# Encoder layer: convolution and state-space mixers, top-4 expert MLP, final norm

A Trainium2 kernel in Tile, and a series of changes to it. Each change is traced through the code, then its result is given.

The kernel runs one encoder layer over 512 tokens of width 1024: a loop over `seq` feeds a convolution branch and a state-space branch, and their merged result passes through `w_o` and is added to x to give `x1`. `chain` stores `x1` in `y_d`, normalises it and routes each token to 4 of 32 experts. The loop over `chunks` loads expert weights by DMA into seven raw buffers, splits them on ScalarE and VectorE into F32R `hi` and `lo` tiles, and multiplies on TensorE into two-bank PSUM tiles tagged `gu0`, `gu1` and `dn`. `leave` scales each expert output, and `scatter` adds it to `y_d` with an accumulating indirect DMA; a last loop normalises `y_d` into `out`. The framework derives every semaphore wait and slot release from the tile accesses in code order.

## The inputs

The reference program's inputs, by name, type and shape:

~~~text
x: float32 [1, 512, 1024]
c: float32 [1, 1024]
ada_w: float32 [1, 1024, 6144]
ada_b: float32 [1, 6144]
norm_mix_g: float32 [1, 1024]
w_in: float32 [1, 1024, 9280]
conf_dw_w: float32 [1, 31, 1024]
conf_dw_b: float32 [1, 1024]
conf_ln_g: float32 [1, 1024]
conf_ln_b: float32 [1, 1024]
conf_out_w: float32 [1, 1024, 1024]
conf_out_b: float32 [1, 1024]
ssm_conv_w: float32 [1, 5, 3072]
ssm_conv_b: float32 [1, 3072]
dt_bias_f: float32 [1, 32]
dt_bias_b: float32 [1, 32]
a_log_f: float32 [1, 32]
a_log_b: float32 [1, 32]
ssm_d: float32 [1, 32]
ssm_norm_g: float32 [1, 2048]
ssm_out_w: float32 [1, 2048, 1024]
w_o: float32 [1, 1024, 1024]
norm_ffn_g: float32 [1, 1024]
router_w: float32 [1, 1024, 32]
router_b: float32 [1, 32]
w_gu: float32 [1, 32, 1024, 2048]
b_gu: float32 [1, 32, 2048]
w_down: float32 [1, 32, 1024, 1024]
b_down: float32 [1, 32, 1024]
final_ada_w: float32 [1024, 2048]
final_ada_b: float32 [2048]
final_norm_g: float32 [1024]
~~~

## The kernel

This version passes the check below. Parts that the changes do not touch are left out, as marked.

~~~python
import math
from contextlib import ExitStack
import concourse.bass as bass
import concourse.tile as tile
from concourse import mybir
from concourse._compat import with_exitstack
F32 = mybir.dt.float32
F32R = mybir.dt.float32r
BF16 = mybir.dt.bfloat16
I32 = mybir.dt.int32
U32 = mybir.dt.uint32
AF = mybir.ActivationFunctionType
ALU = mybir.AluOpType
PSUM = bass.MemoryType.PSUM
DRAM = bass.MemoryType.DRAM
P = 128
T = 512
NT = T // P
D = 1024
KT = D // P
HEADS = 32
HD = 64
NG = 4
HG = HEADS // NG
CONF_K = 31
SSM_K = 5
NE = 32
TOPK = 4
DFF = 1024
EPS = 1e-6
ALPHA = 1.702
LIMIT = 7.0
C_CONF_A, C_CONF_G, C_Z, C_XS, C_B, C_C, C_DT, C_GC, C_GS = (
    0, 1024, 2048, 4096, 6144, 6656, 7168, 7232, 8256)
@with_exitstack
def encoder_layer_kernel(ctx: ExitStack, tc: tile.TileContext, a, out):
    nc = tc.nc
    V, S, G, PE = nc.vector, nc.scalar, nc.gpsimd, nc.tensor
    const = ctx.enter_context(tc.tile_pool(name="const", bufs=1))
    dram = ctx.enter_context(tc.tile_pool(name="dram", bufs=1, space=DRAM))
    def rows_to_all(ap):
        n = ap.shape[-1]
        return bass.AP(tensor=ap.tensor, offset=ap.offset, ap=[[0, P], [1, n]])
    ones = const.tile([P, P], F32, name="ones")
    V.memset(ones, 1.0)
    ident = const.tile([P, P], F32, name="ident")
    upper = const.tile([P, P], F32, name="upper")
    lower = const.tile([P, P], F32, name="lower")
# ... lines 49 to 53 left out
    mhalf = const.tile([P, NT], F32, name="mhalf")
    V.memset(mhalf, -0.5)
    sel = const.tile([2 * HEADS, HEADS], F32R, name="sel")
    V.tensor_add(sel, ident[:2 * HEADS, :HEADS], ident[:2 * HEADS, HEADS:2 * HEADS])
    selw = const.tile([P, HEADS], F32, name="selw")
# ... lines 59 to 62 left out
    dconst = dense.enter_context(tc.tile_pool(name="dconst", bufs=1))
    onesd = dconst.tile([P, P], F32, name="onesd")
    V.memset(onesd, 1.0 / D)
    ps = dense.enter_context(tc.tile_pool(name="ps", bufs=1, space=PSUM, reuse_waits="tile"))
    wp = dense.enter_context(tc.tile_pool(name="wp", bufs=1, reuse_waits="tile"))
    sb = dense.enter_context(tc.tile_pool(name="sb", bufs=1, reuse_waits="tile"))
    sb1 = dense.enter_context(tc.tile_pool(name="sb1", bufs=1, reuse_waits="tile"))
    sb0 = start.enter_context(tc.tile_pool(name="sb0", bufs=1, reuse_waits="tile", side="right"))
    def bank(tag, name, shape=(P, T)):
        bufs = {"mm": 3, "arg": 1, "cv": 1, "ss": 3}[tag]
        return ps.tile(list(shape), F32, tag=tag, bufs=bufs, name=name)
    NWRAW, NWS = 2, 3
    nsplit = [0]
    def wload(src, dims, name):
        raw = wp.tile([P] + dims, F32, tag="raw", bufs=NWRAW, name=name + "_raw")
        nc.sync.dma_start(raw, src)
        return raw, dims, name
    def wsplit(loaded):
        raw, dims, name = loaded
        hi = wp.tile([P] + dims, F32R, tag="hi", bufs=NWS, name=name + "_hi")
        lo = wp.tile([P] + dims, F32R, tag="lo", bufs=NWS, name=name + "_lo")
        S.copy(hi, raw)
        nsplit[0] += 1
        (G if nsplit[0] % 2 == 0 else V).tensor_sub(lo, raw, hi.bitcast(F32))
        return hi, lo
    w_in = a["w_in"][0].rearrange("(k p) n -> p k n", p=P)
    w_so = a["ssm_out_w"][0].rearrange("(j k p) n -> p j k n", p=P, k=KT)
    w_co = a["conf_out_w"][0].rearrange("(k p) n -> p k n", p=P)
    def group_tiles(g):
        return ([("B", g), ("C", g)] + [("X", 4 * g + j) for j in range(4)] + [("Z", 4 * g + j) for j in range(4)])
    NTAPS, SSD_END, TAP0, NADA, ADA0, ADA1, ADA2, NSSD, SPLIT, SSD0, DTP = (
        5, 4, 0, (3, 1, 2), 5, 18, 50, 1.8, (6, 6, 4), 3, 2)
    conf_tiles = [(t, i) for i in range(KT) for t in ("a", "g")]
    def weave(x, y):
        out_, x, y = [], list(x), list(y)
        while x or y:
            if x:
                out_.append(x.pop(0))
            if y:
                out_.append(y.pop(0))
        return out_
    seq = group_tiles(0)
# ... lines 105 to 113 left out
    def src_of(t):
        kind, i = t
        if kind == "co":
            return w_co[:, :, i * P:(i + 1) * P], [KT, P]
        if kind in ("so", "sp"):
            return w_so[:, 0 if kind == "so" else 1, :, i * P:(i + 1) * P], [KT, P]
        if kind == "dt":
            return w_in[:, :, C_DT:C_DT + 2 * HEADS], [KT, 2 * HEADS]
        c0 = {"a": C_CONF_A, "g": C_CONF_G, "X": C_XS, "Z": C_Z, "B": C_B, "C": C_C, "gc": C_GC, "gs": C_GS}[kind]
        return w_in[:, :, c0 + i * P:c0 + (i + 1) * P], [KT, P]
    loaded, parts, halves, ypart, hpart = {}, {}, {}, {}, {}
    def do_load(n):
        if n < len(seq) and n not in loaded and n not in parts:
            src, dims = src_of(seq[n])
            loaded[n] = wload(src, dims, f"w{seq[n][0]}{seq[n][1]}")
    def do_split(n):
        if n < len(seq) and n not in parts:
            parts[n] = wsplit(loaded.pop(n))
    cin = sb0.tile([KT, P], F32, name="cin")
    nc.sync.dma_start(cin, a["c"][0].rearrange("(k p) -> k p", p=P))
    xt = sb0.tile([P, NT, D], F32, name="xt")
    ada_w, ada_b = a["ada_w"][0], a["ada_b"][0]
    prm0 = sb0.tile([3 * KT, P], F32, name="prm0")
# ... lines 137 to 141 left out
    for q in range(2):
        for h in range(2):
            for k in range(KT):
                raw = sb0.tile([P, T], F32, tag="araw", bufs=8, name=f"ada{q}{h}_{k}")
# ... lines 146 to 150 left out
    cact = sb0.tile([KT, P], F32, name="cact")
# ... lines 152 to 157 left out
    cT = const.tile([P, KT], F32, name="cT")
    V.tensor_copy(cT, pc[:, :KT])
    pm0 = dconst.tile([P, 3 * KT], F32, name="pm0")
    V.tensor_copy(pm0, pc[:, 32:56])
    V.tensor_scalar(pm0[:, 2 * KT:], pm0[:, 2 * KT:], 1.0, None, ALU.add)
    ssq = sb0.tile([P, NT], F32, name="ssq")
    rstd = sb0.tile([P, NT], F32, name="rstd")
    junk = sb0.tile([P, D], F32, name="junk")
# ... lines 166 to 172 left out
    for k in range(KT):
# ... lines 174 to 176 left out
        xT = sb0.tile([P, T], F32, name=f"xTs{k}")
# ... lines 178 to 181 left out
    uh = [sb.tile([P, T], F32R, tag="U", bufs=16, name=f"uh{k}") for k in range(KT)]
    ul = [sb.tile([P, T], F32R, tag="U", bufs=16, name=f"ul{k}") for k in range(KT)]
    KH = KT // 2
    def u_half(q):
        accs = [sb0.tile([P, T], F32, tag="acc", bufs=4, name=f"acc{q}{h}") for h in range(2)]
# ... lines 187 to 194 left out
        sh1 = const.tile([P, KH], F32, name=f"sh1{q}")
        sg1 = const.tile([P, KH], F32, name=f"sg1{q}")
# ... lines 197 to 226 left out
    prm1 = sb0.tile([NP1, D], F32, name="prm1")
# ... lines 228 to 230 left out
    prm2 = sb0.tile([6, 3072], F32, name="prm2")
    nc.gpsimd.dma_start(prm2[0:5, :], a["ssm_conv_w"][0])
    nc.gpsimd.dma_start(prm2[5:6, :], a["ssm_conv_b"][0][None, :])
    prm3 = sb0.tile([16, P], F32, name="prm3")
    nc.gpsimd.dma_start(prm3, a["ssm_norm_g"][0].rearrange("(k p) -> k p", p=P))
    dtb = dconst.tile([P, 2, HEADS], F32, name="dtb")
    alog = dconst.tile([P, 2, HEADS], F32, name="alog")
    drow = dconst.tile([P, HEADS], F32, name="drow")
# ... lines 239 to 243 left out
    c2 = dconst.tile([P, 24, 6], F32, name="c2")
# ... lines 245 to 248 left out
    ssm_ng = dconst.tile([P, 16], F32, name="ssm_ng")
    S.copy(ssm_ng, pp[:, 160:176])
    pp = bank("ss", "pp1")
    c1 = dconst.tile([P, KT, NP1], F32, name="c1")
# ... lines 253 to 259 left out
    sbs = mixer.enter_context(tc.tile_pool(name="sbs", bufs=1, reuse_waits="tile", side="right"))
    shared = {"th", "HC", "m1", "lnsum", "lnmu", "araw", "adacc"}
    HCB, DMB = 8, 3
    def w512(tag, bufs, name, dt_=F32):
        return (sb1 if tag in shared else sbs).tile([P, T], dt_, tag=tag, bufs=bufs, name=name)
    def small(name, tag=None):
        return sbs.tile([P, NT, 2, HEADS], F32, tag=tag or name, bufs=2 if tag else 1, name=name)
    def bc4(t):
        return t[:, None].to_broadcast([P, NT, 2, HEADS])
    aneg = sbs.tile([P, 2, HEADS], F32, name="aneg")
    dt, dta, cdec, eA, wst, ddt = (small(n) for n in ("dt", "dta", "cdec", "eA", "wst", "ddt"))
    rsrc = [sbs.tile([64, T], F32, name=f"rsrc{d}") for d in range(2)]
    rcol = [sbs.tile([P, T], F32R, name=f"rcol{d}") for d in range(2)]
    rrow = [[sbs.tile([P, 4, P], F32R, name=f"rrow{j}{d}") for d in range(2)] for j in range(2)]
# ... lines 274 to 325 left out
    def conv5(ps_in, ct):
        acc = w512("cv5", 2, f"v{ct}")
        S.activation(acc, ps_in, AF.Identity, scale=c2[:, ct, 2:3], bias=c2[:, ct, 5:6])
        for k in (0, 1, 3, 4):
            s = k - SSM_K // 2
            lo_, hi_ = max(0, -s), T - max(0, s)
            V.scalar_tensor_tensor(acc[:, lo_:hi_], ps_in[:, lo_ + s:hi_ + s], c2[:, ct, k:k + 1],
                                   acc[:, lo_:hi_], ALU.mult, ALU.add)
        return acc
    def silu2(dst, half):
        t = w512("th", 2, "th")
        S.activation(t, half, AF.Tanh)
        V.scalar_tensor_tensor(dst, t, 1.0, half, ALU.add, ALU.mult)
    def transposes(src, name):
        pt = bank("mm", name)
        for c in range(NT):
            PE.transpose(pt[:, c * P:(c + 1) * P], src[:, c * P:(c + 1) * P], ident)
        return pt, pt.rearrange("p (c n) -> p c n", c=NT)
    grp, gates, merged, tl = {}, {}, [], {}
    hcs, m1s = {}, {}
    m1_d = dram.tile([KT, P, T], F32, name="m1_d")
    gs_d = dram.tile([KT, P, T], F32, name="gs_d")
    ysT_d = dram.tile([16, P, T], F32, name="ysT_d")
    def group(g):
        if g not in grp:
            grp[g] = dict(
                bT=w512("bT", 2, f"bT{g}"), cT=w512("cT", 2, f"cT{g}"),
                btm=sbs.tile([P, NT, P], F32, tag="btm", bufs=2, name=f"btm{g}"),
                x=sbs.tile([P, NT, T], F32, tag="XZ", bufs=3, name=f"xtm{g}"))
        return grp[g]
    def post(t, pt):
# ... lines 357 to 382 left out
        elif kind == "Z":
# ... lines 384 to 387 left out
            if j == 0:
                g["z"] = sbs.tile([P, NT, T], F32, tag="XZ", bufs=3, name=f"z{i // 4}")
# ... lines 390 to 415 left out
        elif kind == "co":
# ... lines 417 to 421 left out
            h_, l_ = (tl["mg"].tile([P, T], F32R, tag="Y", bufs=16, name=f"m{j}{i}") for j in "hl")
# ... lines 423 to 426 left out
    def head8(t, c, d, h0):
        return t[:, c, d, h0:h0 + HG, None].to_broadcast([P, HG, HD])
    def v8(t):
        return t.rearrange("p (h e) -> p h e", h=HG)
    def ssd(g):
# ... lines 432 to 434 left out
        H = {}
        todo = [(0, 0), (1, 3), (0, 1), (1, 2), (0, 2), (1, 1)]
        prev = {0: None, 1: None}
        def weighted(d, c):
            xw = w512("xw", 2, f"xw{g}{d}{c}")
            G.tensor_mul(v8(xw), v8(xtm[:, c, :]), head8(wst, c, d, h0))
            return xw
# ... lines 442 to 462 left out
        def args(c, half):
# ... lines 464 to 477 left out
            dm = sbs.tile([P, 4, P], F32, tag="dm", bufs=DMB, name=f"dm{g}{c}{half}")
# ... lines 479 to 485 left out
        def begin(c):
# ... lines 487 to 489 left out
            cb = sbs.tile([P, P], F32, tag="cb", bufs=2, name=f"cb{g}{c}")
            S.copy(cb, pcb[:, :P])
            cbd = sbs.tile([P, 1], F32, tag="cbd", bufs=2, name=f"cbd{g}{c}")
            cbj = sbs.tile([P, P], F32, tag="cbj", bufs=1, name=f"cbj{g}{c}")
            V.scalar_tensor_tensor(cbj, cb, 1.0, ident, ALU.mult, ALU.mult, accum_out=cbd)
            deff = sbs.tile([P, HG], F32, tag="deff", bufs=2, name=f"deff{g}{c}")
# ... lines 496 to 509 left out
        def masked(dm, cb):
            G.tensor_mul(dm, dm, cb[:, None, :].to_broadcast([P, 4, P]))
        def product(c, half, dm, py):
            for i in range(4):
                h = 4 * half + i
                PE.matmul(py[:, h * HD:(h + 1) * HD], dm[:, i, :], xtm[:, c, h * HD:(h + 1) * HD],
                          start=True, stop=True)
        def gated(c, acc, py):
# ... lines 518 to 520 left out
            sq = sbs.tile([P, 1], F32, tag="sq", bufs=2, name=f"sq{g}{c}")
# ... lines 522 to 526 left out
        def out_(c, acc):
            cs = slice(c * P, (c + 1) * P)
            pt = bank("ss", f"yT{g}{c}")
            for j in range(4):
                PE.transpose(pt[:, j * P:(j + 1) * P], acc[:, j * P:(j + 1) * P], ident)
            yT = w512("yT", 1, f"yT{g}{c}")
            S.copy(yT, pt)
            nc.sync.dma_start(ysT_d[4 * g:4 * g + 4, :, cs].rearrange("k p t -> p k t"),
                              yT.rearrange("p (k t) -> p k t", k=4))
# ... lines 536 to 574 left out
    def conf_norm():
# ... lines 576 to 604 left out
        rs4 = sb1.tile([P, NT], F32, name="lnrs4")
# ... lines 606 to 617 left out
        for i in range(KT):
# ... lines 619 to 622 left out
            x1_, x2_ = (tl["hp"].tile([P, T], F32R, name=f"ht{j}{i}") for j in "hl")
# ... lines 624 to 627 left out
    ada_d = dram.tile([48, P], F32, name="ada_d")
    adac = sb1.tile([P, 48], F32, name="adac")
# ... lines 630 to 632 left out
        def columns(i, h, acc):
            pt = bank("ss", f"ada{i}{h}")
            for j in range(4):
                PE.matmul(pt[:, j:j + 1], acc[:, j * P:(j + 1) * P], ones[:, 0:1], start=True, stop=True)
            V.tensor_copy(adac[:, 8 * i + 4 * h:8 * i + 4 * h + 4], pt[:, 0:4])
# ... lines 638 to 674 left out
    def y_parts(k):
        yr = w512("araw", 3, f"yr{k}")
        nc.sync.dma_start(yr, ysT_d[k])
        if k < KT:
            h_, l_ = (tl["mg"].tile([P, T], F32R, tag="Y", bufs=16, name=f"y{j}{k}") for j in "hl")
        else:
            h_, l_ = (sb.tile([P, T], F32R, tag="U", bufs=16, name=f"y{j}{k}") for j in "hl")
        S.activation(h_, yr, AF.Copy, scale=ssm_ng[:, k:k + 1])
        V.scalar_tensor_tensor(l_, yr, ssm_ng[:, k:k + 1], h_.bitcast(F32), ALU.mult, ALU.subtract)
        ypart[k] = (h_, l_)
    def product_of(n):
        t = seq[n]
        if n in early:
            return product_part(n, range(KH, KT), early.pop(n))
        if t[0] == "sp":
            pt = halves.pop(t[1])
        else:
            pt = bank("mm", f"p{t[0]}{t[1]}")
        if t[0] == "so":
            halves[t[1]] = pt
        return product_part(n, range(KT), pt)
    def open_tail():
        tl["g2"] = tl["keep"].tile([P, D], F32, name="row_g2")
        tl["sc"] = sc = tl_stack.enter_context(tc.tile_pool(name="tlc", bufs=1, reuse_waits="tile", side="right"))
        for nm in ("g1", "gv", "sh2"):
            tl[nm] = sc.tile([P, D], F32, name="row_" + nm)
        for nm, i in (("g1", 0), ("sh2", 1), ("gv", 2), ("g2", 3)):
            nc.sync.dma_start(tl[nm], rows_to_all(ada_d[8 * i:8 * i + 8, :].rearrange("a b -> (a b)")))
        g_ = sc.tile([P, D], F32, tag="vtm", bufs=2, name="g_")
# ... lines 704 to 706 left out
    def open_router():
        sc = tl["sc"]
        rw = sc.tile([P, KT, NE], F32, name="rw")
        nc.sync.dma_start(rw, a["router_w"][0].rearrange("(k p) e -> p k e", p=P))
        rb = sc.tile([P, NE], F32, name="rb")
        nc.sync.dma_start(rb, rows_to_all(a["router_b"][0]))
        rr_ = sc.tile([3 * KT, P], F32, tag="rr", bufs=1, name="rrows")
# ... lines 714 to 717 left out
        rc = sc.tile([P, 3, KT], F32, name="rc")
# ... lines 719 to 728 left out
    WOE = 2
    def load_wo():
        k = len(wo_load)
        raw = wr.tile([P, D], F32, tag="wraw", bufs=3, name=f"wraw{k}")
        wo_load.append((nc.sync.dma_start(raw, a["w_o"][0, k * P:(k + 1) * P, :]), raw))
    def split_wo():
        k = len(wo)
        raw = wo_load[k][1]
        hi = (wr if k < WOE else wl).tile([P, D], F32R, name=f"woh{k}")
        lo = (wr if k < WOE else wl).tile([P, D], F32R, name=f"wol{k}")
        S.copy(hi, raw)
        V.tensor_sub(lo, raw, hi.bitcast(F32))
        wo.append((hi, lo))
# ... lines 742 to 749 left out
    def background(ntaps, nssd, nada=2):
        nonlocal conv_live
        for p_ in list(posts):
            if next(p_, "end") == "end":
                posts.remove(p_)
        for j, rate in enumerate((nssd, nada, ntaps)):
            credit[j] += rate
        if not ssds:
            credit[0] = 0.0
        while credit[0] >= 1.0 and ssds:
            credit[0] -= 1.0
            if next(ssds[0], "end") == "end":
                ssds.pop(0)
        while credit[1] >= 1.0:
            credit[1] -= 1.0
            if next(ada, "end") in ("end", False):
                credit[1] = 0.0
        while credit[2] >= 1.0 and conv_live:
            credit[2] -= 1.0
            r = next(conv, "end")
            if r == "end":
                conv_live = False
            if r is not True:
                credit[2] = 0.0
    def ada_rate(n):
        if "keep" in tl:
            return NADA[2] if "taps" in tl else 0
        return NADA[0] if ADA0 < n < ADA1 else NADA[1] if n > ADA2 else 0
    while n < len(seq):
        t = seq[n]
        if t == ("gs", SSD_END):
# ... lines 781 to 785 left out
            tl["keep"] = ctx.enter_context(tc.tile_pool(name="keep", bufs=1, reuse_waits="tile", side="right"))
            tl["mg"] = tl_mg.enter_context(tc.tile_pool(name="mg", bufs=1, reuse_waits="tile", side="right"))
            wr = tl_mg.enter_context(tc.tile_pool(name="wr", bufs=1, reuse_waits="tile", side="right"))
            tl["hp"] = tl_hp.enter_context(tc.tile_pool(name="hp", bufs=1, reuse_waits="tile", side="right"))
        if t[0] == "gs" and t[1] >= SSD_END:
            for k in range(KT):
                if k * (KT - SSD_END) // KT == t[1] - SSD_END:
# ... lines 793 to 828 left out
    NRAW, NEARLY, NHL, HK = 7, 6, 4, 2
    NS, ND, NSMALL, NOVR = 2, 2, 16, 24
    NB, HB, FIXED = NE + ND, P // 2, 100
    NLARGE = NE - NS - NSMALL
# ... lines 833 to 835 left out
    ovr = keep.tile([1, 2 * NOVR + 2], I32, name="ovr")
    osel = keep.tile([2 * NE, NOVR], F32R, name="osel")
    selb = keep.tile([2 * NE, NB], F32R, name="selb")
    expb = keep.tile([1, NB], I32, name="expb")
    w_0 = keep.tile([P, NS], F32, name="w_0")
    toks_0 = keep.tile([P, NS], I32, name="toks_0")
    w_b = keep.tile([P, NB], F32, name="w_b")
    toks_b = keep.tile([P, NB], I32, name="toks_b")
    iota_e = keep.tile([P, NE], F32, name="iota_e")
    moe = ExitStack()
    mw = moe.enter_context(tc.tile_pool(name="mw", bufs=1, reuse_waits="tile"))
    scp = moe.enter_context(tc.tile_pool(name="scp", bufs=1, reuse_waits="tile"))
    tlps, tlw = ExitStack(), ExitStack()
    ps = tlps.enter_context(tc.tile_pool(name="tlps", bufs=1, space=PSUM, reuse_waits="tile"))
    wl = tlw.enter_context(tc.tile_pool(name="wl", bufs=1, reuse_waits="tile"))
    def ob(name):
        return ps.tile([P, T], F32, tag="o", bufs=3, name=name)
    def wa_(name):
        return ps.tile([P, T], F32, tag="wa", bufs=4, name=name)
    def wo_product(tt, n, ks, pt):
        ts_, cs = slice(tt * P, (tt + 1) * P), slice(n * T, (n + 1) * T)
        for k in ks:
            l, r = [m[:, ts_] for m in merged[k]], wo[k]
            PE.matmul(pt, l[0], r[0][:, cs], start=(k == 0), stop=False)
            PE.matmul(pt, l[1], r[0][:, cs], start=False, stop=False)
            PE.matmul(pt, l[0], r[1][:, cs], start=False, stop=(k == KT - 1))
    def load_x(tt):
        x1.append(x1p.tile([P, D], F32, tag="x1", bufs=X1B, name=f"x1_{tt}"))
        nc.sync.dma_start(x1[tt], a["x"][0, tt * P:(tt + 1) * P, :])
# ... lines 865 to 873 left out
    x1p = tl_stack.enter_context(tc.tile_pool(name="x1p", bufs=1, reuse_waits="tile", side="right"))
    su = scp.tile([P, P], BF16, name="su")
    sub_ = scp.tile([P, P], F32, name="sub_")
    V.tensor_sub(sub_, upper, ident)
    V.tensor_copy(su, sub_)
    ones_b = scp.tile([P, P], BF16, name="ones_b")
    V.memset(ones_b, 1.0)
    G.iota(iota_e, pattern=[[1, NE]], base=0, channel_multiplier=0, allow_small_or_imprecise_dtypes=True)
    zero_c = scp.tile([P, 1], F32, name="zero_c")
    V.memset(zero_c, 0.0)
    iota_r = scp.tile([P, P], F32, name="iota_r")
    G.iota(iota_r, pattern=[[1, P]], base=0, channel_multiplier=0, allow_small_or_imprecise_dtypes=True)
    rpos = scp.tile([P, NB], F32, name="rpos")
    def put(places_, first):
        places_ = list(places_)
        step = places_[1] - places_[0] if len(places_) > 1 else 1
        G.iota(rpos[:, places_[0]:places_[-1] + 1:step], pattern=[[1, len(places_)]], base=first, channel_multiplier=0,
               allow_small_or_imprecise_dtypes=True)
# ... lines 892 to 900 left out
    NONE = 2 * T
    tok = scp.tile([P, NT], I32, name="tok")
    G.iota(tok, pattern=[[P, NT]], base=0, channel_multiplier=1)
    tokm = scp.tile([P, NT], F32, name="tokm")
    V.tensor_copy(tokm, tok)
    V.tensor_scalar(tokm, tokm, float(-NONE), None, ALU.add)
    tab_d = dram.tile([(T + HB) * NE, 2], I32, name="tab_d")
    v_d = dram.tile([T, D], F32, name="v_d")
    y_d = dram.tile([T, D], F32, name="y_d")
    for k in range(KT):
        if len(wo_load) < KT:
            load_wo()
        if len(wo) < KT:
            split_wo()
        for tt in range(2):
            for n in range(2):
                wo_product(tt, n, [k], was[tt][n])
        if k in (3, 5, 7):
            load_x(len(x1))
    open_router()
    ohb, ents, dests = [], [], []
    pslot = ps.tile([P, T], F32, tag="slot", bufs=1, name="pslot")
    zero_b = scp.tile([P, P], BF16, name="zero_b")
# ... lines 924 to 926 left out
    def chain(tt):
        ts_ = slice(tt * P, (tt + 1) * P)
        def st(name, n, dt_=F32, bufs=2):
            return (scp if bufs == NT else sc).tile([P] + (n if isinstance(n, list) else [n]), dt_, tag=name, bufs=bufs,
                                                    name=f"{name}{tt}")
        vT = st("vT", [KT, P], bufs=1)
        v = sc.tile([P, D], F32, tag="vtm", bufs=2, name=f"v{tt}")
# ... lines 934 to 959 left out
        V.tensor_add(sq, sq2[:, 0:1], sq2[:, 1:2])
        S.activation(sq, sq, AF.Copy, bias=EPS, scale=1.0 / D)
        G.tensor_tensor(sq, sq, mhalf[:, 0:1], ALU.pow)
        nc.sync.dma_start(y_d[ts_, :], x1[tt])
        c0, c1_ = slice(0, T), slice(T, D)
        S.activation(v[:, c0], x1[tt][:, c0], AF.Copy, scale=sq)
        G.tensor_mul(v[:, c0], v[:, c0], tl["gv"][:, c0])
        G.tensor_add(v[:, c0], v[:, c0], tl["sh2"][:, c0])
        V.scalar_tensor_tensor(v[:, c1_], x1[tt][:, c1_], sq, tl["gv"][:, c1_], ALU.mult, ALU.mult)
        V.tensor_add(v[:, c1_], v[:, c1_], tl["sh2"][:, c1_])
        vs.append(v)
        if tt < NT - 1:
            nc.sync.dma_start(v_d[ts_, :], v)
        yield
        lg, mx, ix, ixf = st("lg", NE), st("mx", 8), st("ix", 8, U32), st("ixf", TOPK)
# ... lines 975 to 1028 left out
    def go_on(tt, n):
        for _ in range(n):
            next(chains[tt])
# ... lines 1032 to 1044 left out
    def places():
        H = 2 * NE
        pplace = ps.tile([P, 2, T], F32, tag="dn", bufs=1, name="pplace")
        def pbk(name):
            return pplace[:, 1, :]
        work = ms.tile([P, D], F32, tag="hh", bufs=2, name="pwork")
        used = [360]
        def t1(name, n=1, rows_=H):
            used[0] += n
            return work[:rows_, used[0] - n:used[0]]
# ... lines 1055 to 1086 left out
        for s_ in slots:
            pst = pbk("pst")
            PE.transpose(pst[:H, 0:P], s_, ident)
            t_ = ms.tile([H, P], F32, tag="hl", bufs=2, name=f"slotsT{len(sT)}")
# ... lines 1091 to 1101 left out
        su64 = ms.tile([H, 2, NE], F32, tag="hh", bufs=2, name="su64")
# ... lines 1103 to 1141 left out
    def scatter_table():
        fill = ms.tile([P, (T + HB) * NE // P, 2], I32, tag="hy", bufs=3, name="fill")
        V.memset(fill[:, :, 0], NONE)
        V.memset(fill[:, :, 1], 0)
        nc.sync.dma_start(tab_d.rearrange("(p n) c -> p n c", p=P), fill)
        scats = []
        for tt in range(NT):
            for k in range(TOPK):
                scats.append(nc.gpsimd.indirect_dma_start(
                    out=tab_d, out_offset=bass.IndirectOffsetOnAxis(ap=dests[tt][:, k:k + 1], axis=0),
                    in_=ents[tt][:, k, :], in_offset=None))
        for n, s1 in enumerate(scats):
            for s2 in scats[:n]:
                tc.declare_no_dep(s1.ins, s2.ins, reason="rows of other assignments")
    ovr_d = dram.tile([2, NOVR], I32, name="ovr_d")
    regs = {}
    steps = [[p] + [NE + d for d in range(ND) if double_at[d] == p] for p in range(NE)]
    small = set(small_at) | set(range(NE, NB))
    def rows(b):
        return slice(0, HB if b in small else P)
    def expert(s):
        if s not in regs:
            regs[s] = nc.sync.value_load(expb[0:1, s:s + 1], min_val=0, max_val=NE - 1)
        return regs[s]
    def weights_of(s):
        if s < NS:
            return a["w_gu"][0, s], a["w_down"][0, s]
        e_ = expert(s)
        return (a["w_gu"][0][bass.ds(e_, 1)].rearrange("o p n -> (o p) n"),
                a["w_down"][0][bass.ds(e_, 1)].rearrange("o p n -> (o p) n"))
    chunks = []
    for s in range(NE + 1):
        if s < NE:
            chunks += [("gu", s, k) for k in range(KT)]
        if s > 0:
            chunks += [("dn", s - 1, k) for k in range(4)]
# ... lines 1178 to 1180 left out
    def m_load(n, dma=nc.sync):
        if n >= len(chunks):
            return
        kind, s, k = chunks[n]
        wg, wd = weights_of(s)
        j = n % NRAW
        raw = (mw if j < NEARLY else mw2).tile([P, 2 * DFF], F32, tag=f"raw{j}", bufs=1, name=f"mr{n}")
        double = len(steps[s]) == 2
        if kind == "gu" and not double:
            last_load[0] = dma.dma_start(raw, wg[k * P:(k + 1) * P, :])
        elif kind == "gu":
            n_, kp = divmod(k, 4)
            for kk in range(2):
                r = (2 * kp + kk) * P
                nc.sync.dma_start(raw[:, kk * D:(kk + 1) * D].rearrange("p (h c) -> p h c", h=2),
                                  wg[r:r + P, :].rearrange("p (h m) -> p h m", h=2)[:, :, n_ * T:(n_ + 1) * T])
        elif not double:
            last_load[0] = nc.sync.dma_start(raw.rearrange("p (k n) -> p k n", k=2),
                              wd[2 * k * P:2 * (k + 1) * P, :].rearrange("(k p) n -> p k n", p=P))
        else:
            n_, kq = divmod(k, 2)
            nc.sync.dma_start(raw.rearrange("p (k n) -> p k n", k=4),
                              wd[4 * kq * P:4 * (kq + 1) * P, n_ * T:(n_ + 1) * T].rearrange("(k p) n -> p k n", p=P))
        raws[n] = raw
    with tc.issue_after(wo_load[-1][0].ins):
        for n in range(NEARLY):
            m_load(n)
    ms = mw2 = None
    slot = {}
    def m_split(n):
        if n >= len(chunks):
            return
        raw = raws.pop(n)
        hi = mh.tile([P, 2 * DFF], F32R, tag="hi", bufs=NHL, name=f"mh{n}")
        lo = mh.tile([P, 2 * DFF], F32R, tag="lo", bufs=NHL, name=f"ml{n}")
        S.copy(hi, raw)
        V.tensor_sub(lo, raw, hi.bitcast(F32))
        hls[n] = (hi, lo)
    order = [b for st_ in steps for b in st_]
    def gather_block(b, w_, tok_, sel_):
        if b in order:
            x_ = xg[order.index(b) % 2]
        else:
            x_ = ms.tile([P, D], F32, tag="sg", bufs=1, name="xo")
            V.memset(x_, 0.0)
        r = rows(b)
        x_ = x_[r]
        gathered.append(nc.gpsimd.indirect_dma_start(
            out=x_, out_offset=None, in_=v_d, in_offset=bass.IndirectOffsetOnAxis(ap=tok_[r], axis=0),
            bounds_check=T - 1, oob_is_err=False))
        slot[b] = dict(w=w_[r], tok=tok_[r], sel=sel_, x=x_)
    def gather(s):
        if s >= NE:
            return
        for b in steps[s]:
            if b < NS:
                gather_block(b, w_0[:, b:b + 1], toks_0[:, b:b + 1], sel[:, b:b + 1])
            else:
                gather_block(b, w_b[:, b:b + 1], toks_b[:, b:b + 1], selb[:, b:b + 1])
    def two_parts(src, name, b, scale=None):
        n = HB if b in small else P
        pt = ps.tile([P, KT, P], F32, tag="tr", bufs=1, name="tr" + name)[:, :, :n]
        for k in range(KT):
            PE.transpose(pt[:, k, :], src[:, k * P:(k + 1) * P], ident[:n, :n])
        both = ms.tile([P, KT, P], F32R, tag=name + "h", bufs=2, name=name + "h")
        if b in small:
            hi, lo = both[:, :, :n], both[:, :, n:]
        else:
            hi, lo = both, ms.tile([P, KT, P], F32R, tag=name + "l", bufs=2, name=name + "l")
# ... lines 1250 to 1255 left out
        return both if b in small else hi, lo
    def x_parts(s):
        if s < NE:
            for b in steps[s]:
                if b in small:
                    slot[b]["fold"] = f_ = folds[small_at.index(b) % 2 if b < NE else 2]
                    G.tensor_copy(f_[:HB, :HB], selb[:, b:b + 1].bitcast(F32).to_broadcast([H2, HB]))
                slot[b]["xT"] = two_parts(slot[b]["x"], "x", b)
    SILU_LIMIT = ALPHA * LIMIT / (1.0 + math.exp(-ALPHA * LIMIT))
    def act(b, gate, up, c0, n):
        q, r = slot[b], rows(b)
        if "h" not in q:
            q["h"] = ms.tile([P, DFF], F32, tag="hy", bufs=3, name=f"h{b}")[r]
        sg = ms.tile([P, DFF], F32, tag="sg", bufs=1, name=f"sg{b}")[r, c0:c0 + n]
        h = q["h"][:, c0:c0 + n]
        S.activation(sg, gate[r], AF.Silu, scale=ALPHA)
        V.tensor_scalar(h, up[r], LIMIT + 1.0, 1.0 - LIMIT, ALU.min, ALU.max)
        V.scalar_tensor_tensor(h, sg, SILU_LIMIT, h, ALU.min, ALU.mult)
    def h_parts(blocks):
        for b in blocks:
            slot[b]["hT"] = two_parts(slot[b].pop("h"), "h", b, 1.0 / ALPHA)
    def leave(b, cols, pd):
        q, r = slot[b], rows(b)
        if "y" not in q:
            q["y"] = ms.tile([P, D], F32, tag="hy", bufs=3, name=f"y{b}")[r]
        V.scalar_tensor_tensor(q["y"][:, cols], pd[r], q["w"], tl["g2"][r, cols], ALU.mult, ALU.mult)
    def scatter(b):
        q = slot.pop(b)
        nc.gpsimd.indirect_dma_start(out=y_d, out_offset=bass.IndirectOffsetOnAxis(ap=q["tok"], axis=0),
                                     in_=q["y"], in_offset=None, bounds_check=T - 1, oob_is_err=False,
                                     compute_op=ALU.add)
    def bias(pt, b, tab, cols):
        PE.matmul(pt, slot[b]["sel"].to_broadcast([2 * NE, P]), tab[:2 * NE, cols], start=False, stop=True)
    def three3(pt, l, r, k, w, cols, first):
        PE.matmul(pt, l[:, k, :], w[0][:, cols], start=first, stop=False)
        PE.matmul(pt, r[:, k, :], w[0][:, cols], start=False, stop=False)
        PE.matmul(pt, l[:, k, :], w[1][:, cols], start=False, stop=False)
    def two2(pt, l, k, w, cols, first):
        PE.matmul(pt, l[:, k, :], w[0][:, cols], start=first, stop=False)
        PE.matmul(pt, l[:, k, :], w[1][:, cols], start=False, stop=(k == KT - 1))
    def lower(pt, tab):
        S.copy(tab[HB:], pt[HB:])
    def folded(pt, b, tab):
        PE.matmul(pt, slot[b]["fold"], tab, start=False, stop=True, skip_group_check=True)
    def banks(tag, b):
        return ps.tile([P, 2, T], F32, tag=tag, bufs=1, name=f"{tag}_{b}")
    def flat(pt):
        return pt.rearrange("p j n -> p (j n)")
    def parts(b, src, k, pt, w, cols, first):
        if b in small:
            two2(pt, slot[b][src][0], k, w, cols, first)
        else:
            three3(pt, *slot[b][src], k, w, cols, first)
    pend, late = {}, []
    def act_small(b, gate, up, cols):
        for (pt, c0, n), at in zip(((gate, 0, D), (up, D, D)) if cols is None else
                                   ((gate, cols.start, T), (up, D + cols.start, T)), range(2)):
            for j in range(n // T):
                folded(pt[:, j * T:(j + 1) * T], b, bgu[:, c0 + j * T:c0 + (j + 1) * T])
        act(b, gate, up, 0 if cols is None else cols.start, D if cols is None else T)
    def out_small(b, pt, cols, last):
        for c0 in range(cols.start, cols.stop, T):
            folded(pt[:, c0 - cols.start:c0 - cols.start + T], b, bdn[:, c0:c0 + T])
            leave(b, slice(c0, c0 + T), pt[:, c0 - cols.start:c0 - cols.start + T])
        if last:
            scatter(b)
    def m_product(n, kind, blocks, k):
        w = hls.pop(n)
        b = blocks[0]
        if kind == "gu" and len(blocks) == 1:
            if k == 0:
                pend["gu"] = [banks(f"gu{i}", b) for i in range(2)]
            gate, up = (flat(x) for x in pend["gu"])
            for j in range(4):
                cs, pt = slice(j * T, (j + 1) * T), pend["gu"][j // 2][:, j % 2, :]
                parts(b, "xT", k, pt, w, cs, k == 0)
                if k == KT - 1 and b not in small:
                    bias(pt, b, bgu, cs)
            if k == KT - 1:
                if b in small:
                    lower(gate, bgu[:, 0:D])
                    lower(up, bgu[:, D:])
                    late.append(lambda: act_small(b, gate, up, None))
                else:
                    act(b, gate, up, 0, D)
        elif kind == "gu":
            n_, kp = divmod(k, 4)
            if kp == 0:
                pend["gu"] = [banks(tag, b_) for tag, b_ in zip(("dn", "gu0") if n_ else ("gu0", "gu1"), blocks)]
            for kk in range(2):
                for i, b_ in enumerate(blocks):
                    for h in range(2):
                        cs = slice(kk * D + h * T, kk * D + (h + 1) * T)
                        parts(b_, "xT", 2 * kp + kk, pend["gu"][i][:, h, :], w, cs, kp == 0 and kk == 0)
            if kp == 3:
                cols = slice(n_ * T, (n_ + 1) * T)
                (g1_, u1_), (g2_, u2_) = ([x[:, h, :] for h in range(2)] for x in pend["gu"])
                for h, pt in enumerate((g1_, u1_)):
                    bias(pt, b, bgu, slice(h * D + n_ * T, h * D + (n_ + 1) * T))
                act(b, g1_, u1_, n_ * T, T)
                for h, pt in enumerate((g2_, u2_)):
                    lower(pt, bgu[:, h * D + n_ * T:h * D + (n_ + 1) * T])
                late.append(lambda: act_small(blocks[1], g2_, u2_, cols))
        elif len(blocks) == 1:
            if k == 0:
                pend["dn"] = banks("gu0" if b == NE - 1 else "dn", b)
            for kk in range(2):
                for j in range(2):
                    cs = slice(kk * D + j * T, kk * D + (j + 1) * T)
                    parts(b, "hT", 2 * k + kk, pend["dn"][:, j, :], w, cs, k == 0 and kk == 0)
            if k == 3:
                pt = flat(pend["dn"])
                if b in small:
                    lower(pt, bdn)
                    out_small(b, pt, slice(0, D), True)
                else:
                    for j in range(2):
                        cs = slice(j * T, (j + 1) * T)
                        bias(pt[:, cs], b, bdn, cs)
                        leave(b, cs, pt[:, cs])
                    scatter(b)
        else:
            n_, kq = divmod(k, 2)
            if kq == 0:
                pend["dn"] = banks("gu1" if n_ else "dn", b)
            for kk in range(4):
                for i, b_ in enumerate(blocks):
                    parts(b_, "hT", 4 * kq + kk, pend["dn"][:, i, :], w, slice(kk * T, (kk + 1) * T), kq == 0 and kk == 0)
            if kq == 1:
                cs, (p1_, p2_) = slice(n_ * T, (n_ + 1) * T), [pend["dn"][:, i, :] for i in range(2)]
                bias(p1_, b, bdn, cs)
                leave(b, cs, p1_)
                if n_:
                    scatter(b)
                lower(p2_, bdn[:, cs])
                late.append(lambda: out_small(blocks[1], p2_, cs, n_ == 1))
    tlw.close()
    mw2 = moe.enter_context(tc.tile_pool(name="mw2", bufs=1, reuse_waits="tile"))
    xgp = moe.enter_context(tc.tile_pool(name="xgp", bufs=1, reuse_waits="tile"))
    xg = [xgp.tile([P, D], F32, name=f"xg{j}") for j in range(2)]
    for x_ in xg:
        G.memset(x_, 0.0)
    for n in range(NEARLY, NRAW):
        m_load(n)
    with tc.issue_after(last_load[0].ins):
        nc.sync.dma_start(v_d[(NT - 1) * P:, :], vs[-1])
    gather(0)
    gather(1)
    tl_stack.close()
    tl_mg.close()
    mh = moe.enter_context(tc.tile_pool(name="mh", bufs=1, reuse_waits="tile"))
    ms = moe.enter_context(tc.tile_pool(name="ms", bufs=1, reuse_waits="tile"))
    slots12 = ms.tile([P, 4 * NE], F32, name="slots12")
# ... lines 1409 to 1411 left out
    ps = moe.enter_context(tc.tile_pool(name="mps", bufs=1, space=PSUM, reuse_waits="tile"))
# ... lines 1413 to 1420 left out
    bgu = ms.tile([P, 2 * DFF], F32R, name="bgu")
    bdn = ms.tile([P, D], F32R, name="bdn")
    folds = [ms.tile([P, P], F32R, name=f"fold{j}") for j in range(3)]
# ... lines 1424 to 1427 left out
    for b_, src, more in ((bgu[:H2, 0:D], a["b_gu"][0][:, 0:D], 0.0), (bgu[:H2, D:], a["b_gu"][0][:, D:], 1.0),
                          (bdn[:H2], a["b_down"][0], 0.0)):
        raw = ms.tile([H2, D], F32, tag="hy", bufs=3, name="braw")
        for j in range(2):
            nc.gpsimd.dma_start(raw[j * NE:(j + 1) * NE, :], src)
        biases.append((b_, raw, more))
    def bias_table(b_, raw, more):
        if more:
            V.tensor_scalar(raw, raw, more, None, ALU.add)
        S.copy(b_, raw)
        V.tensor_sub(b_[NE:], raw[NE:], b_[NE:].bitcast(F32))
    def final_rows():
        for x_, nm, i in zip(xg, ("shf", "gf"), (4, 5)):
            tl[nm] = x_
            nc.sync.dma_start(x_, rows_to_all(ada_d[8 * i:8 * i + 8, :].rearrange("a b -> (a b)")))
        tl["g_"] = ms.tile([P, D], F32, tag="hy", bufs=3, name="gfin")
        nc.sync.dma_start(tl["g_"], rows_to_all(a["final_norm_g"]))
    for n, (kind, s, k) in enumerate(chunks):
        if n:
            m_load(n + NRAW - 1)
        if n == len(chunks) - 4:
            with tc.issue_after(last_load[0].ins):
                final_rows()
        m_split(n + NHL - 1)
        now, late[:] = list(late), []
        m_product(n, kind, steps[s], k)
        for f_ in now:
            f_()
        if s == 0 and kind == "gu" and k < KT - 1:
            next(placing, None)
            if k >= KT - 1 - len(biases):
                bias_table(*biases[k - KT + 1 + len(biases)])
        if kind == "gu" and k == (4 if s == 0 else KT - 1):
            x_parts(s + 1)
        if kind == "gu" and k == KT - 1:
            gather(s + 2)
        if kind == "gu" and s == 1 and k == 3:
            h_parts(steps[0])
        if kind == "dn" and s + 1 < NE and k == (3 if steps[s + 1][-1] in small else HK):
            h_parts(steps[s + 1])
    V.scalar_tensor_tensor(tl["gf"], tl["gf"], 1.0, tl["g_"], ALU.add, ALU.mult)
    n_rest = nc.values_load(ovr[0:1, 2 * NOVR:2 * NOVR + 1], min_val=0, max_val=NOVR)
    n_any = nc.values_load(ovr[0:1, 2 * NOVR + 1:2 * NOVR + 2], min_val=0, max_val=1)
    with tc.For_i(0, n_any, 1):
        scatter_table()
    with tc.For_i(0, n_rest, 1) as b:
        er = ms.tile([1, 2], I32, tag="er", bufs=1, name="er")
        nc.sync.dma_start(er, ovr_d[:, bass.ds(b, 1)].rearrange("r o -> o r"))
        e_ = nc.sync.value_load(er[0:1, 0:1], min_val=0, max_val=NE - 1)
        r_ = nc.sync.value_load(er[0:1, 1:2], min_val=0, max_val=T - HB)
        os_ = ms.tile([2 * NE, 1], F32R, tag="os", bufs=1, name="os_")
        V.tensor_copy(os_, osel[:, bass.ds(b, 1)])
        t_ = ms.tile([P, 2], I32, tag="otab", bufs=1, name="otab")
# ... lines 1481 to 1486 left out
        gather_block(NB, t_[:, 1:2].bitcast(F32), t_[:, 0:1], os_)
        for n in range(base, min(base + NRAW, len(chunks))):
            m_load(n)
        slot[NB]["xT"] = two_parts(slot[NB]["x"], "x", NB)
        for n in range(NHL - 1):
            m_split(base + n)
        for n in range(base, len(chunks)):
            if n > base:
                m_load(n + NRAW - 1)
            m_split(n + NHL - 1)
            m_product(n, chunks[n][0], [NB], chunks[n][2])
            if n == base + KT - 1:
                h_parts([NB])
    fin = []
    for tt in range(NT):
        f12 = mw.tile([P, 2, D], F32, tag=f"raw{tt}", bufs=1, name=f"fin{tt}")
        f1, f2 = f12[:, 0, :], f12[:, 1, :]
        nc.sync.dma_start(f1, y_d[tt * P:(tt + 1) * P, :])
        sq = ms.tile([P, 1], F32, name=f"fsq{tt}")
        S.activation(f2, f1, AF.Square, accum_out=sq)
        S.activation(sq, sq, AF.Copy, bias=EPS, scale=1.0 / D)
        G.tensor_tensor(sq, sq, mhalf[:, 0:1], ALU.pow)
        V.scalar_tensor_tensor(f2, f1, sq, tl["gf"], ALU.mult, ALU.mult)
        fin.append(f2)
    for tt in range(NT):
        for n in range(2):
            cs = slice(n * T, (n + 1) * T)
            (G if tt == 0 else V).tensor_add(fin[tt][:, cs], fin[tt][:, cs], tl["shf"][:, cs])
        nc.sync.dma_start(out[0, tt * P:(tt + 1) * P, :], fin[tt])
    moe.close()
_INS = ['x', 'c', 'ada_w', 'ada_b', 'norm_mix_g', 'w_in', 'conf_dw_w', 'conf_dw_b', 'conf_ln_g', 'conf_ln_b', 'conf_out_w', 'conf_out_b', 'ssm_conv_w', 'ssm_conv_b', 'dt_bias_f', 'dt_bias_b', 'a_log_f', 'a_log_b', 'ssm_d', 'ssm_norm_g', 'ssm_out_w', 'w_o', 'norm_ffn_g', 'router_w', 'router_b', 'w_gu', 'b_gu', 'w_down', 'b_down', 'final_ada_w', 'final_ada_b', 'final_norm_g']
_OUTS = [((1, 512, 1024), 'float32')]
def kernel(**inputs):
# ... lines 1520 to 1526 left out
    for name in _INS:
# ... lines 1528 to 1531 left out
        args.append(nc.dram_tensor(f"in_{name}_dram", a.shape, _mybir.dt.from_np(a.dtype), kind="ExternalInput").ap())
    for i, (shape, dtype) in enumerate(_OUTS):
        dt = _mybir.dt.from_np(_np.dtype(dtype))
        args.append(nc.dram_tensor(f"out_{i}_dram", shape, dt, kind="ExternalOutput").ap())
# ... lines 1536 to 1541 left out
~~~

## The check

Each version is built for the chip and then run in the instruction-level simulator with its race detector on. The run must end, and the outputs must be finite and agree with the reference within bounds. A version can fail by a data race (a PSUM bank conflict among them), a semaphore race, a deadlock, NaN or inf, wrong values, a read of memory that it has not written, or a refusal by the build. The simulator fills memory that was never written with NaN and refuses most reads of bytes that still belong to an earlier tile. Tile gives a tile its slot at its first write; tiles of one tag take their slots in the order in which the code first writes them, while other ready work may be reordered; a deadlock over slots is found when the kernel is built.

## Change 1, to the kernel above

~~~diff
--- before.py
+++ after.py
@@ -1170,11 +1170,15 @@
         return (a["w_gu"][0][bass.ds(e_, 1)].rearrange("o p n -> (o p) n"),
                 a["w_down"][0][bass.ds(e_, 1)].rearrange("o p n -> (o p) n"))
     chunks = []
+    def mixed(s):
+        return 0 < s < NE - 1 and len(steps[s]) == len(steps[s - 1]) == 1
     for s in range(NE + 1):
-        if s < NE:
-            chunks += [("gu", s, k) for k in range(KT)]
-        if s > 0:
-            chunks += [("dn", s - 1, k) for k in range(4)]
+        gu_ = [("gu", s, k) for k in range(KT)] if s < NE else []
+        dn_ = [("dn", s - 1, k) for k in range(4)] if s > 0 else []
+        if mixed(s):
+            chunks += gu_[0:4] + dn_[0:1] + gu_[4:6] + dn_[1:2] + gu_[6:] + dn_[2:]
+        else:
+            chunks += gu_ + dn_
     raws, hls = {}, {}
     last_load = [None]
     gathered = []
~~~

For single-block neighbours, the change interleaves the four "dn" chunks of step s - 1 among the eight "gu" chunks of step s. Two things are to be checked: whether h_parts for each step still runs after act has filled its h and before its first "dn" product, and whether the "dn", "gu0" and "gu1" banks open at the same time hold separate sums.

In a mixed pass s the chunks run gu 0-3, dn 0, gu 4-5, dn 1, gu 6-7, dn 2, dn 3, the dn chunks belonging to step s - 1. A large block's `act` is issued at gu 7, and `h_parts(steps[s])` follows dn 2 (`HK`), one chunk later. A small block puts `act_small` into `late` at gu 7; it runs after the product of dn 2, and its `h_parts` follows dn 3. The first dn chunk of step s lies in pass s + 1. Step 0's `h_parts` comes at gu 3 of step 1, directly before dn 0. Each h is full before `h_parts`, and each hT precedes its products.

`banks` opens [P, 2, T] F32 tiles, two 2 KiB banks each. `mixed` demands one block in both steps, so gu uses `gu0` and `gu1` while dn uses `dn`; `pend` keeps them under separate keys. Per the Trainium skill's page "PSUM — Partial Sum Buffer", a first matmul clears written-bits only in its own bank, so the three open tiles hold separate sums.

Verdict: it passes the check.

Result: the version passed the check.

## Change 2, to the kernel above

~~~diff
--- before.py
+++ after.py
@@ -92,6 +92,7 @@
         return ([("B", g), ("C", g)] + [("X", 4 * g + j) for j in range(4)] + [("Z", 4 * g + j) for j in range(4)])
     NTAPS, SSD_END, TAP0, NADA, ADA0, ADA1, ADA2, NSSD, SPLIT, SSD0, DTP = (
         5, 4, 0, (3, 1, 2), 5, 18, 50, 1.8, (6, 6, 4), 3, 2)
+    ZERO_Y = 24
     conf_tiles = [(t, i) for i in range(KT) for t in ("a", "g")]
     def weave(x, y):
         out_, x, y = [], list(x), list(y)
@@ -344,6 +345,8 @@
     grp, gates, merged, tl = {}, {}, [], {}
     hcs, m1s = {}, {}
     m1_d = dram.tile([KT, P, T], F32, name="m1_d")
+    x1_d = dram.tile([T, D], F32, name="x1_d")
+    y_d = dram.tile([T, D], F32, name="y_d")
     gs_d = dram.tile([KT, P, T], F32, name="gs_d")
     ysT_d = dram.tile([16, P, T], F32, name="ysT_d")
     def group(g):
@@ -777,6 +780,12 @@
         return NADA[0] if ADA0 < n < ADA1 else NADA[1] if n > ADA2 else 0
     while n < len(seq):
         t = seq[n]
+        if n == ZERO_Y:
+            zy = w512("th", 2, "zy")
+            V.memset(zy, 0.0)
+            for tt in range(NT):
+                for h in range(2):
+                    nc.sync.dma_start(y_d[tt * P:(tt + 1) * P, h * T:(h + 1) * T], zy)
         if t == ("gs", SSD_END):
             while ssds:
                 background(NTAPS if n >= TAP0 else 0, 3)
@@ -906,7 +915,6 @@
     V.tensor_scalar(tokm, tokm, float(-NONE), None, ALU.add)
     tab_d = dram.tile([(T + HB) * NE, 2], I32, name="tab_d")
     v_d = dram.tile([T, D], F32, name="v_d")
-    y_d = dram.tile([T, D], F32, name="y_d")
     for k in range(KT):
         if len(wo_load) < KT:
             load_wo()
@@ -960,7 +968,7 @@
         V.tensor_add(sq, sq2[:, 0:1], sq2[:, 1:2])
         S.activation(sq, sq, AF.Copy, bias=EPS, scale=1.0 / D)
         G.tensor_tensor(sq, sq, mhalf[:, 0:1], ALU.pow)
-        nc.sync.dma_start(y_d[ts_, :], x1[tt])
+        nc.sync.dma_start(x1_d[ts_, :], x1[tt])
         c0, c1_ = slice(0, T), slice(T, D)
         S.activation(v[:, c0], x1[tt][:, c0], AF.Copy, scale=sq)
         G.tensor_mul(v[:, c0], v[:, c0], tl["gv"][:, c0])
~~~

The change declares y_d earlier, fills it with zeros from zy at chunk ZERO_Y, and stores x1 to a new buffer x1_d. Two things are to be checked: whether the zero stores cover y_d and land before scatter adds to it, and whether out still contains every term it had, x1 included.

`zy` is a [128, 512] F32 tile set to 0.0 on VectorE. With tt from 0 to 3 and h from 0 to 1, eight stores write 8 × 65,536 = 524,288 elements, which is all of the 512 × 1024 `y_d`. They are traced in the loop over `seq`, ahead of the expert loop. `scatter` touches the same DRAM tile, so the tracked dependency makes its add wait for the completion of the stores. The zeros cover `y_d` and land first.

`chain` now stores `x1[tt]` to `x1_d`. That name is introduced by this diff and stands in two lines of it: the declaration and this store. Nothing loads it. `y_d`, which used to start as `x1`, starts as 0.0, and `scatter` adds pd times `q["w"]` times `tl["g2"]`.

The final loop takes `f1` from `y_d`, squares it, scales by `sq` and `tl["gf"]`, and adds `tl["shf"]`. It normalises the expert sum alone, where it should normalise x1 plus that sum. The residual is lost, so `out` is finite but wrong.

Verdict: it gives wrong values.

Result: the version gave wrong values.

~~~text
output 0 (1, 512, 1024): relative error 7.311e-01 (under 2e-2 is asked for); farthest at (0, 341, 382): -32.981544494628906 for 51.04685592651367
~~~

## Change 3, to the kernel above

~~~diff
--- before.py
+++ after.py
@@ -92,6 +92,7 @@
         return ([("B", g), ("C", g)] + [("X", 4 * g + j) for j in range(4)] + [("Z", 4 * g + j) for j in range(4)])
     NTAPS, SSD_END, TAP0, NADA, ADA0, ADA1, ADA2, NSSD, SPLIT, SSD0, DTP = (
         5, 4, 0, (3, 1, 2), 5, 18, 50, 1.8, (6, 6, 4), 3, 2)
+    ZERO_Y = 24
     conf_tiles = [(t, i) for i in range(KT) for t in ("a", "g")]
     def weave(x, y):
         out_, x, y = [], list(x), list(y)
@@ -344,6 +345,8 @@
     grp, gates, merged, tl = {}, {}, [], {}
     hcs, m1s = {}, {}
     m1_d = dram.tile([KT, P, T], F32, name="m1_d")
+    x1_d = dram.tile([T, D], F32, name="x1_d")
+    y_d = dram.tile([T, D], F32, name="y_d")
     gs_d = dram.tile([KT, P, T], F32, name="gs_d")
     ysT_d = dram.tile([16, P, T], F32, name="ysT_d")
     def group(g):
@@ -777,6 +780,12 @@
         return NADA[0] if ADA0 < n < ADA1 else NADA[1] if n > ADA2 else 0
     while n < len(seq):
         t = seq[n]
+        if n == ZERO_Y:
+            zy = w512("th", 2, "zy")
+            V.memset(zy, 0.0)
+            for tt in range(NT):
+                for h in range(2):
+                    nc.sync.dma_start(y_d[tt * P:(tt + 1) * P, h * T:(h + 1) * T], zy)
         if t == ("gs", SSD_END):
             while ssds:
                 background(NTAPS if n >= TAP0 else 0, 3)
@@ -906,7 +915,6 @@
     V.tensor_scalar(tokm, tokm, float(-NONE), None, ALU.add)
     tab_d = dram.tile([(T + HB) * NE, 2], I32, name="tab_d")
     v_d = dram.tile([T, D], F32, name="v_d")
-    y_d = dram.tile([T, D], F32, name="y_d")
     for k in range(KT):
         if len(wo_load) < KT:
             load_wo()
@@ -960,7 +968,7 @@
         V.tensor_add(sq, sq2[:, 0:1], sq2[:, 1:2])
         S.activation(sq, sq, AF.Copy, bias=EPS, scale=1.0 / D)
         G.tensor_tensor(sq, sq, mhalf[:, 0:1], ALU.pow)
-        nc.sync.dma_start(y_d[ts_, :], x1[tt])
+        nc.sync.dma_start(x1_d[ts_, :], x1[tt])
         c0, c1_ = slice(0, T), slice(T, D)
         S.activation(v[:, c0], x1[tt][:, c0], AF.Copy, scale=sq)
         G.tensor_mul(v[:, c0], v[:, c0], tl["gv"][:, c0])
@@ -1278,7 +1286,7 @@
         q, r = slot[b], rows(b)
         if "y" not in q:
             q["y"] = ms.tile([P, D], F32, tag="hy", bufs=3, name=f"y{b}")[r]
-        V.scalar_tensor_tensor(q["y"][:, cols], pd[r], q["w"], tl["g2"][r, cols], ALU.mult, ALU.mult)
+        S.activation(q["y"][:, cols], pd[r], AF.Copy, scale=q["w"])
     def scatter(b):
         q = slot.pop(b)
         nc.gpsimd.indirect_dma_start(out=y_d, out_offset=bass.IndirectOffsetOnAxis(ap=q["tok"], axis=0),
@@ -1445,6 +1453,9 @@
     for n, (kind, s, k) in enumerate(chunks):
         if n:
             m_load(n + NRAW - 1)
+        if n == 3 * KT:
+            n_rest = nc.values_load(ovr[0:1, 2 * NOVR:2 * NOVR + 1], min_val=0, max_val=NOVR)
+            n_any = nc.values_load(ovr[0:1, 2 * NOVR + 1:2 * NOVR + 2], min_val=0, max_val=1)
         if n == len(chunks) - 4:
             with tc.issue_after(last_load[0].ins):
                 final_rows()
@@ -1466,8 +1477,6 @@
         if kind == "dn" and s + 1 < NE and k == (3 if steps[s + 1][-1] in small else HK):
             h_parts(steps[s + 1])
     V.scalar_tensor_tensor(tl["gf"], tl["gf"], 1.0, tl["g_"], ALU.add, ALU.mult)
-    n_rest = nc.values_load(ovr[0:1, 2 * NOVR:2 * NOVR + 1], min_val=0, max_val=NOVR)
-    n_any = nc.values_load(ovr[0:1, 2 * NOVR + 1:2 * NOVR + 2], min_val=0, max_val=1)
     with tc.For_i(0, n_any, 1):
         scatter_table()
     with tc.For_i(0, n_rest, 1) as b:
@@ -1498,10 +1507,15 @@
             if n == base + KT - 1:
                 h_parts([NB])
     fin = []
+    for j in range(2):
+        tl["x1", j] = (mw2 if j else mw).tile([P, 2, D], F32, tag=f"raw{6 * j}", bufs=1, name=f"x1f{j}")
+        nc.sync.dma_start(tl["x1", j], x1_d[2 * j * P:2 * (j + 1) * P, :].rearrange("(t p) n -> p t n", p=P))
     for tt in range(NT):
-        f12 = mw.tile([P, 2, D], F32, tag=f"raw{tt}", bufs=1, name=f"fin{tt}")
+        f12 = mw.tile([P, 2, D], F32, tag=f"raw{tt + 1}", bufs=1, name=f"fin{tt}")
         f1, f2 = f12[:, 0, :], f12[:, 1, :]
         nc.sync.dma_start(f1, y_d[tt * P:(tt + 1) * P, :])
+        V.tensor_mul(f1, f1, tl["g2"])
+        V.tensor_add(f1, f1, tl["x1", tt // 2][:, tt % 2, :])
         sq = ms.tile([P, 1], F32, name=f"fsq{tt}")
         S.activation(f2, f1, AF.Square, accum_out=sq)
         S.activation(sq, sq, AF.Copy, bias=EPS, scale=1.0 / D)
~~~

The change zeroes y_d early, keeps x1 in x1_d, moves the tl["g2"] product and the residual add to the final loop, and loads n_rest and n_any earlier. Two things are to be checked: whether x1 and tl["g2"] each enter out exactly once, and whether ovr is final when values_load reads it at n == 3 * KT.

`y_d` receives eight [128, 512] zero stores, 524,288 elements in all, and then the adds of `scatter`, each pd times `q["w"]`. `chain` writes `x1[tt]` to its 128 rows of `x1_d`. The final loop forms `f1` = `y_d`, multiplies by `tl["g2"]`, which lives in the still open pool `keep`, and adds `tl["x1", tt // 2][:, tt % 2, :]`. `x1f0` holds rows 0-255 and `x1f1` rows 256-511, so tt picks its own 128 rows. The result is x1 + g2 × sum, each factor once. The buffers use `raw0`, `raw6` and `raw1` to `raw4`, six different slots.

Pass 0 has chunks 0-7 and pass 1 has chunks 8-19, so n == 24 is gu chunk 4 of step 2. `next(placing, None)` is called under `s == 0` and `k < KT - 1`, at n = 0 to 6. Every part of that generator the loop traces, and all code ahead of the loop, precedes the new `values_load`, and tracked read-after-write dependencies hold the loads behind the writes. Both registers therefore receive the final counts.

Verdict: it passes the check.

Result: the version passed the check.

## Change 4, on top of change 3

~~~diff
--- before.py
+++ after.py
@@ -968,7 +968,7 @@
         V.tensor_add(sq, sq2[:, 0:1], sq2[:, 1:2])
         S.activation(sq, sq, AF.Copy, bias=EPS, scale=1.0 / D)
         G.tensor_tensor(sq, sq, mhalf[:, 0:1], ALU.pow)
-        nc.sync.dma_start(x1_d[ts_, :], x1[tt])
+        nc.sync.dma_start(y_d[ts_, :], x1[tt])
         c0, c1_ = slice(0, T), slice(T, D)
         S.activation(v[:, c0], x1[tt][:, c0], AF.Copy, scale=sq)
         G.tensor_mul(v[:, c0], v[:, c0], tl["gv"][:, c0])
~~~

The change makes chain store x1[tt] to y_d in place of x1_d, leaving the final loop as it is. Two things are to be checked: whether y_d holds only the sum of the expert outputs when the final loop multiplies it by tl["g2"], and whether every row of x1_d that x1f0 and x1f1 load has been written.

`y_d` is first zeroed by the eight stores of `zy`. `chain` then writes `x1[tt]` over its four row blocks, and `scatter` adds the expert rows, so `y_d` holds x1 plus the sum when the final loop reads it. `V.tensor_mul(f1, f1, tl["g2"])` would gate x1 together with the experts. That is a fault, but a finite one, visible only when outputs are compared.

`x1_d` came into the version it starts from with one declaration, one store in `chain` and one load line run for j = 0 and 1. This diff redirects the store, so none of the 512 × 1024 elements is written. The load for j = 0 moves rows 0 to 255 into `x1f0`, 256 × 1024 elements of NaN.

That load stands before the loop over tt, ahead of the first product with `tl["g2"]`, so the unwritten buffer is met first. `V.tensor_add` would carry the NaN into every row of `f1`. A chip would add whatever those DRAM bytes held, and x1 would enter only through the gate, so the values would be wrong there as well.

Verdict: it produces NaN or inf.

Result: the version produced NaN or inf.

~~~text
NonfiniteError: x1_d_496 has 262144 nan elements, 100%
~~~

## Change 5, on top of change 3

~~~diff
--- before.py
+++ after.py
@@ -915,6 +915,7 @@
     V.tensor_scalar(tokm, tokm, float(-NONE), None, ALU.add)
     tab_d = dram.tile([(T + HB) * NE, 2], I32, name="tab_d")
     v_d = dram.tile([T, D], F32, name="v_d")
+    y_d = dram.tile([T, D], F32, name="y_d")
     for k in range(KT):
         if len(wo_load) < KT:
             load_wo()
~~~

The change adds a second declaration of y_d after v_d, keeping the earlier one beside x1_d. Two things are to be checked: whether the pool dram, with bufs=1, can hold both tiles named y_d, and whether the y_d that scatter adds to and the final loop reads is the one that the zy stores filled.

Both calls assign to `y_d` in pool `dram`, with `bufs=1`, the same name and no tag, so they fall on one tag. The first tile is accessed by the eight `zy` stores at n == `ZERO_Y`, in the loop over `seq`. Those stores wait for nothing of the second tile. No circle over a slot arises.

The second call binds the Python name `y_d` anew. By then the `zy` stores have been traced against the first tile. `scatter` and the final loop look the name up when they run, after the rebinding, so `out=y_d` and `y_d[tt * P:(tt + 1) * P, :]` mean the second tile. `chain` stores to `x1_d`.

The second tile thus gets only adds. As the Trainium skill's page "DMA: Bandwidth & Descriptors" states, an accumulating DMA reads its destination before writing it. Here nothing has set the second tile, which the simulator holds as NaN; NaN plus a value stays NaN, and `f1` loads it. A chip would add onto bytes that no write to this tile has set.

Verdict: it produces NaN or inf.

Result: the version produced NaN or inf.

~~~text
NonfiniteError: y_d_6868 has 131072 nan elements, 100%
~~~

## Change 6, on top of change 1

~~~diff
--- before.py
+++ after.py
@@ -1449,6 +1449,9 @@
     for n, (kind, s, k) in enumerate(chunks):
         if n:
             m_load(n + NRAW - 1)
+        if n == 3 * KT:
+            n_rest = nc.values_load(ovr[0:1, 2 * NOVR:2 * NOVR + 1], min_val=0, max_val=NOVR)
+            n_any = nc.values_load(ovr[0:1, 2 * NOVR + 1:2 * NOVR + 2], min_val=0, max_val=1)
         if n == len(chunks) - 4:
             with tc.issue_after(last_load[0].ins):
                 final_rows()
@@ -1461,17 +1464,15 @@
             next(placing, None)
             if k >= KT - 1 - len(biases):
                 bias_table(*biases[k - KT + 1 + len(biases)])
-        if kind == "gu" and k == (4 if s == 0 else KT - 1):
+        if kind == "gu" and k == (4 if s == 0 else 6 if mixed(s) else KT - 1):
             x_parts(s + 1)
         if kind == "gu" and k == KT - 1:
             gather(s + 2)
-        if kind == "gu" and s == 1 and k == 3:
-            h_parts(steps[0])
-        if kind == "dn" and s + 1 < NE and k == (3 if steps[s + 1][-1] in small else HK):
+        if kind == "gu" and s > 0 and k == 1:
+            h_parts(steps[s - 1])
+        if kind == "dn" and s == NE - 2 and k == 3:
             h_parts(steps[s + 1])
     V.scalar_tensor_tensor(tl["gf"], tl["gf"], 1.0, tl["g_"], ALU.add, ALU.mult)
-    n_rest = nc.values_load(ovr[0:1, 2 * NOVR:2 * NOVR + 1], min_val=0, max_val=NOVR)
-    n_any = nc.values_load(ovr[0:1, 2 * NOVR + 1:2 * NOVR + 2], min_val=0, max_val=1)
     with tc.For_i(0, n_any, 1):
         scatter_table()
     with tc.For_i(0, n_rest, 1) as b:
~~~

The change moves h_parts to the second "gu" chunk of the following step, x_parts one chunk earlier in mixed steps, and the n_rest and n_any loads to n == 3 * KT. Two things are to be checked: whether act has filled each h before h_parts reads it and hT is ready before its "dn" products, and whether ovr is final at the new values_load.

A large block's last `act` is traced at gu 7 of its step. A small block's `act_small` sits in `late` and runs after the next chunk's product: dn 2 in a mixed pass, dn 0 in another, gu 0 of step 1 after step 0. All of these precede gu 1 of the following step, where `h_parts(steps[s - 1])` now stands. The first dn chunk of step s - 1 comes after gu 3 in a mixed pass s and after gu 7 otherwise, so hT is ready. Step 31 has no following gu chunk; its `h_parts` comes at dn 3 of step 30, behind gu 7 of step 31 and directly before its own dn 0. At gu 6, `x_parts(s + 1)` reads rows that `gather(s + 1)` requested at gu 7 of step s - 1. If step s + 1 has two blocks, its second `xh` tile waits for gu 7 of step s, whose split is traced three chunks before that product, so no circle closes.

Passes 0 and 1 hold 8 and 12 chunks, so n == 24 lies in pass 2. `next(placing, None)` runs at n = 0 to 6. Those parts and the code ahead of the loop are traced before the new `values_load`, and its tracked reads of `ovr` wait for their writes.

Verdict: it passes the check.

Result: the version passed the check.

## Change 7, on top of change 3

~~~diff
--- before.py
+++ after.py
@@ -1286,7 +1286,7 @@
         q, r = slot[b], rows(b)
         if "y" not in q:
             q["y"] = ms.tile([P, D], F32, tag="hy", bufs=3, name=f"y{b}")[r]
-        S.activation(q["y"][:, cols], pd[r], AF.Copy, scale=q["w"])
+        V.scalar_tensor_tensor(q["y"][:, cols], pd[r], q["w"], tl["g2"][r, cols], ALU.mult, ALU.mult)
     def scatter(b):
         q = slot.pop(b)
         nc.gpsimd.indirect_dma_start(out=y_d, out_offset=bass.IndirectOffsetOnAxis(ap=q["tok"], axis=0),
~~~

The change makes leave use V.scalar_tensor_tensor with q["w"] and tl["g2"] again, leaving the final loop as it is. Two things are to be checked: whether pd[r], q["w"], tl["g2"][r, cols] and q["y"] cover the same partitions for both block sizes, and whether tl["g2"] multiplies each expert output exactly once on its way to out.

`rows(b)` gives r as 64 rows for a small block and 128 for a large one. `pd[r]` and `tl["g2"][r, cols]` are cut by r in the call. `gather_block` stored `q["w"]` as `w_[r]`, and `q["y"]` is a [128, 1024] tile cut by `[r]`. All four start at partition 0 and cover the same rows, and each `cols` is 512 wide. `pd` is the single PSUM input, `tl["g2"]` lies in SBUF and `q["w"]` is a pointer scalar, so the instruction is legal.

`q["y"]` is now pd × w × g2. `scatter` adds it to `y_d`, which the `zy` stores set to zero, so `y_d` holds g2 times the weighted expert sum. The final loop still runs `V.tensor_mul(f1, f1, tl["g2"])`, which makes it g2 × g2 times the sum, and then adds x1 once.

A column with gate value 2 gets 4, and one with -0.5 gets 0.25; only gates of 0 or 1 are unharmed. The rows normalised into `out` therefore carry a squared gate, and the values are wrong.

Verdict: it gives wrong values.

Result: the version gave wrong values.

~~~text
output 0 (1, 512, 1024): relative error 8.907e-01 (under 2e-2 is asked for); farthest at (0, 401, 128): 101.34091186523438 for -95.25800323486328
~~~
